# A change to a kernel

A Trainium2 kernel in raw Bass. Each change is traced through the code before it is run; then its result is given, and at the end why.

## The inputs

From the reference program:

~~~python
D_MODEL = 1024
BATCH = 1
SEQ = 2048
DEPTH = 1
DEC_BATCH = 8
DEC_SEQ = 8
PAST_LEN = 16384
PAGE_SIZE = 128
N_META = 16
HEAD_DIM = 64
ATT_HEADS = D_MODEL // HEAD_DIM
KV_HEADS = ATT_HEADS // 4
GQA_GROUP = ATT_HEADS // KV_HEADS
ATT_WIDTH = ATT_HEADS * HEAD_DIM
KV_WIDTH = KV_HEADS * HEAD_DIM
WINDOW = 128
ATT_SCALE = HEAD_DIM ** -0.5
ML_HEADS = 4
ML_WIDTH = D_MODEL
ML_DHEAD = ML_WIDTH // ML_HEADS
CHUNK = 128
ROPE_THETA = 10000.0
RMS_EPS = 1e-6
IN_WIDTHS = (ATT_WIDTH, KV_WIDTH, KV_WIDTH, ATT_WIDTH, ML_WIDTH, ML_WIDTH, ML_WIDTH, ML_WIDTH, ML_WIDTH, ML_HEADS, ML_HEADS, D_MODEL, D_MODEL)
N_IN = sum(IN_WIDTHS)
F_GATE_OFF = sum(IN_WIDTHS[:10])
kernel_name = "hybrid_swa_sink_mlstm_gated_merge_step"
_drawn_inputs = setup_inputs
def setup_inputs(seed: int = 0) -> dict:
    key = jax.random.key(seed)
    ks = jax.random.split(key, 20)
    f32 = jnp.float32
    x_prompt = jax.random.normal(ks[0], (BATCH, SEQ, D_MODEL), f32)
    x_sample = jax.random.normal(ks[1], (DEC_BATCH, DEC_SEQ, D_MODEL), f32)
    cache_win_k = jax.random.normal(ks[2], (DEPTH, DEC_BATCH, WINDOW, KV_HEADS, HEAD_DIM), f32)
    cache_win_v = jax.random.normal(ks[3], (DEPTH, DEC_BATCH, WINDOW, KV_HEADS, HEAD_DIM), f32)
    cache_meta_k = jax.random.normal(ks[4], (DEPTH, DEC_BATCH, N_META, KV_HEADS, HEAD_DIM), f32)
    cache_meta_v = jax.random.normal(ks[5], (DEPTH, DEC_BATCH, N_META, KV_HEADS, HEAD_DIM), f32)
    state_C = 0.05 * jax.random.normal(ks[6], (DEPTH, DEC_BATCH, ML_HEADS, ML_DHEAD, ML_DHEAD), f32)
    state_n = 0.1 * jnp.abs(jax.random.normal(ks[7], (DEPTH, DEC_BATCH, ML_HEADS, ML_DHEAD), f32))
    state_m = jax.random.normal(ks[8], (DEPTH, DEC_BATCH, ML_HEADS), f32)
    meta_tokens = jax.random.normal(ks[9], (N_META, D_MODEL), f32)
    g_pre = 1.0 + 0.05 * jax.random.normal(ks[10], (DEPTH, D_MODEL), f32)
    w_in = jax.random.normal(ks[11], (DEPTH, D_MODEL, N_IN), f32) * (D_MODEL ** -0.5)
    b_in = 0.02 * jax.random.normal(ks[12], (DEPTH, N_IN), f32)
    b_in = b_in.at[:, F_GATE_OFF:F_GATE_OFF + ML_HEADS].add(jnp.linspace(3.0, 6.0, ML_HEADS, dtype=f32))
    sinks = 0.5 * jax.random.normal(ks[13], (DEPTH, ATT_HEADS), f32)
    w_pa = jax.random.normal(ks[14], (DEPTH, ATT_WIDTH, D_MODEL), f32) * (ATT_WIDTH ** -0.5)
    w_pb = jax.random.normal(ks[15], (DEPTH, ML_WIDTH, D_MODEL), f32) * (ML_WIDTH ** -0.5)
    w_out = jax.random.normal(ks[16], (DEPTH, D_MODEL, D_MODEL), f32) * (D_MODEL ** -0.5)
    g_post = 1.0 + 0.05 * jax.random.normal(ks[17], (DEPTH, D_MODEL), f32)
    return {"x_prompt": x_prompt, "x_sample": x_sample,
            "cache_win_k": cache_win_k, "cache_win_v": cache_win_v,
            "cache_meta_k": cache_meta_k, "cache_meta_v": cache_meta_v,
            "state_C": state_C, "state_n": state_n, "state_m": state_m,
            "meta_tokens": meta_tokens, "g_pre": g_pre, "w_in": w_in, "b_in": b_in, "sinks": sinks,
            "w_pa": w_pa, "w_pb": w_pb, "w_out": w_out, "g_post": g_post}
def setup_inputs(seed=0):
    import zlib
    import numpy as np
    out = dict(_drawn_inputs(seed))
    spreads = {}
    factors = {'sinks': 8.0}
    for name, (base, spread) in spreads.items():
        noise = np.random.default_rng([zlib.crc32(name.encode()), seed]).standard_normal(out[name].shape)
        drawn = base * np.exp(spread * noise) if base else spread * noise
        out[name] = __import__('jax').numpy.asarray(drawn.astype(out[name].dtype))
    for name, factor in factors.items():
        out[name] = (out[name] * factor).astype(out[name].dtype)
    return out
~~~

## The kernel

This version passes the check below. Parts that the changes do not touch are left out, as marked.

~~~python
from contextlib import ExitStack
import numpy as np
import concourse.bass as bass
from concourse import mybir
F32 = mybir.dt.float32
F32R = mybir.dt.float32r
ACT = mybir.ActivationFunctionType
ALU = mybir.AluOpType
AX_X = mybir.AxisListType.X
P = 128
D = 1024
KT = D // P
# ... lines 13 to 20 left out
KVH = 4
# ... lines 22 to 26 left out
MD = 256
# ... lines 28 to 42 left out
C_IF = C_ZM + D
C_GA = C_IF + 2 * MH
C_GB = C_GA + D
# ... lines 46 to 150 left out
    slot = staged(k, c)
# ... lines 152 to 180 left out
def prelude(nc, k):
    with ExitStack() as ctx:
# ... lines 183 to 186 left out
        def sem(name):
            return k.sem(name)
# ... lines 189 to 366 left out
        def _(dve):
# ... lines 368 to 433 left out
            link(V.memset(k.vaug[:, :, MD:MD + 1], 1.0))
# ... lines 435 to 527 left out
def mlstm(nc, k):
    A, B, C = 0, 2 * MD, 4 * MD
    with ExitStack() as ctx:
# ... lines 531 to 534 left out
        def sem(name):
            return k.sem(name)
# ... lines 537 to 540 left out
        to = sb("ml_to", [P, MD])
# ... lines 542 to 549 left out
        wqk = sb("ml_wqk", [P, P])
# ... lines 551 to 561 left out
        p_s, p_n, p_u = pb("ml_ps"), pb("ml_pn"), [pb("ml_pu0"), pb("ml_pu1")]
        proj_a, proj_b, proj_c = sem("proj_a"), sem("proj_b"), sem("proj_c")
        qk_ready, vo_ready, z_ready = sem("qk_ready"), sem("vo_ready"), sem("z_ready")
# ... lines 565 to 569 left out
        kw_ready, n_done, u_done, um_done = sem("kw_ready"), sem("n_done"), sem("u_done"), sem("um_done")
# ... lines 571 to 591 left out
        def prepared(n):
            unit, part = (n - 1) // 3, (n - 1) % 3
            if n < 1 or unit >= N_PASS * KH:
                return ()
            return range(N_PAIR * unit + 2 * part, N_PAIR * unit + (2, 4, 7)[part])
        def split_plan(h, t, part):
# ... lines 598 to 601 left out
            return [((proj_a, proj_b, proj_c)[c // 4], NT * (h + 1), k.ML[h] + 10 + c)
                    for c in plan.get((t, part), ()) if c < chunks]
        def load_bias(eng, h):
            for i, c in enumerate((C_QM, C_KM, C_VM, C_OM, C_ZM)):
                eng.dma_start(bias[:, h % 2, i * MD:(i + 1) * MD],
                              k.b_in[0:1, c + h * MD:c + (h + 1) * MD].to_broadcast([P, MD])).then_inc(bias_in[h % 2], 16)
        @block.sync
        def _(sp):
            load_bias(sp, 0)
# ... lines 611 to 621 left out
            def store_prep(c):
                unit = c // N_PAIR
                sp.wait_ge(prep_lo, c + 1)
                sp.dma_start(k.w_split[unit // KH, PREP[c % N_PAIR], :, :, unit % KH, :],
                             prep_split[:, c % 2].bitcast(F32)).then_inc(prep_out[c % 2], 16)
            load_prep(0)
            def slot(h, t, n, u, half):
                if isinstance(t, int) and t == 0:
                    if h + 1 < MH:
                        if h >= 1:
                            sp.wait_ge(z_ready, NT * h)
                        load_bias(sp, h + 1)
# ... lines 634 to 637 left out
                for c in prepared(n - 1):
                    store_prep(c)
                    if c % N_PAIR == N_PAIR - 1 and c + 1 < N_PAIR * N_PASS * KH:
                        load_prep(c // N_PAIR + 1)
# ... lines 642 to 681 left out
            for s in prep_out:
                sp.wait_ge(s, 16 * N_PAIR * N_PASS * KH // 2)
        @block.scalar
        def _(act):
# ... lines 686 to 724 left out
            def splits(h, t, part):
                for block_free, count, c in split_plan(h, t, part):
# ... lines 727 to 734 left out
        def _(pool):
# ... lines 736 to 749 left out
            def prepare(c):
                G = nc.gpsimd
                unit, i = c // N_PAIR, c % N_PAIR
# ... lines 753 to 758 left out
                elif slot == T3:
# ... lines 760 to 764 left out
                elif slot == T4:
# ... lines 766 to 776 left out
        def _(dve):
# ... lines 778 to 780 left out
            def evict_a(h, n):
                dve.wait_ge(bias_in[h % 2], 80 * (h // 2 + 1))
                dve.wait_ge(proj_a, n + 1)
# ... lines 784 to 787 left out
            def evict_b(h, n, u):
                dve.wait_ge(proj_b, n + 1)
# ... lines 790 to 792 left out
                V.tensor_tensor(k.vaug[:, u, 0:MD], p_b[:, 0:MD], bias[:, h % 2, B:B + MD], ALU.add)
                V.tensor_tensor(o[:, u], p_b[:, MD:2 * MD], bias[:, h % 2, B + MD:C], ALU.add).then_inc(vo_ready, 1)
            def evict_c(h, n, u):
                dve.wait_ge(proj_c, n + 1)
                V.tensor_tensor(z[:, u], p_c[:, 0:MD], bias[:, h % 2, C:C + MD], ALU.add).then_inc(z_ready, 1)
            evict_a(0, 0)
            evict_b(0, 0, 0)
            evict_c(0, 0, 0)
            def slot(h, t, n, u, half):
                tile0 = isinstance(t, int) and t == 0
                last = isinstance(t, int) and t == NPT
                more = not (last and h == MH - 1)
                hn = h + 1 if last else h
                tc = bass.ds(t, 1)
                if more:
                    evict_a(hn, n + 1)
# ... lines 809 to 811 left out
                if not is_first(n, 1):
                    dve.wait_ge(n_done, n)
                    dve.wait_ge(wexp_ready, n)
                V.tensor_tensor(qat[:, :, :], qkt[:, 0:JD, :], rows[:, u, 1, :].unsqueeze(1).to_broadcast([P, JD, P]),
                                ALU.mult).then_inc(qat_ready, 1)
                V.scalar_tensor_tensor(out=wlog[:, :], in0=rows[:, u, 0, :], scalar=k.g_col[:, h, tc],
                                       in1=k.lmask[:, 0 if tile0 else 1, :], op0=ALU.add,
                                       op1=ALU.min).then_inc(wlog_ready, 1)
                if tile0:
                    dve.wait_ge(qat_ready, n + 1)
                    dve.wait_ge(qz_clear, 1)
                    V.tensor_copy(own_rows, qat[:, :, S0:P].rearrange("p j (b t) -> p b j t", t=DT)).then_inc(qz_ready, 1)
                    if h:
                        dve.wait_ge(nout_ready, 2 * (h - 1) + 1)
                    V.tensor_copy(cs[:, :, :, MD], n0_head(h)).then_inc(ncol_ready, 1)
                if more:
                    evict_b(hn, n + 1, 1 - u)
                dve.wait_ge(tanh_ready, n + 1)
                V.scalar_tensor_tensor(out=zo[:, :], in0=to[:, :], scalar=1.0, in1=z[:, u], op0=ALU.add,
                                       op1=ALU.mult).then_inc(zo_ready, 1)
                dve.wait_ge(s_done, n + 1)
                dve.wait_ge(wexp_ready, n + 1)
                V.scalar_tensor_tensor(out=wqk[:, :], in0=p_s[:, 2 * P:3 * P], scalar=MD ** -0.5, in1=wexp[:, :],
                                       op0=ALU.mult, op1=ALU.mult).then_inc(wqk_ready, 1)
                dve.wait_ge(zo_ready, n + 1)
# ... lines 837 to 844 stand in the diff
                    dve.wait_ge(um_done, h + 1)
# ... lines 846 to 851 stand in the diff
                dve.wait_ge(den_step, 3 * n + 1)
                V.tensor_tensor(den[:, 1:2], p_n[:, MD:MD + 1], den[:, 0:1], ALU.max).then_inc(den_step, 1)
                dve.wait_ge(den_step, 3 * n + 2)
                V.reciprocal(den[:, 2:3], den[:, 1:2]).then_inc(den_step, 1)
                dve.wait_ge(den_step, 3 * n + 3)
                dve.wait_ge(gate_ready, n + 1)
                if not is_first(n, 1):
                    dve.wait_ge(y_tr, n)
                V.scalar_tensor_tensor(out=y[:, :], in0=p_n[:, 0:MD], scalar=den[:, 2:3], in1=gate[:, :],
                                       op0=ALU.mult, op1=ALU.mult).then_inc(y_ready, 1)
                if tile0:
                    for b in range(NB):
                        c = NB * h + b
                        for j in range(JD):
                            dve.wait_ge(us_done if j else us_half, c + 1)
                            V.scalar_tensor_tensor(out=cs[:, b, j, :], in0=cs[:, b, j, :],
                                                   scalar=k.al_smp[:, b, h:h + 1], in1=p_u[j][:, 0:MD + 1],
                                                   op0=ALU.mult, op1=ALU.add).then_inc(cs_ready if j else cs_half, 1)
                    dve.wait_ge(cs_half, NB * (h + 1))
                    dve.wait_ge(cs_ready, NB * (h + 1))
                    V.tensor_copy(nout_head(h), cs[:, :, :, MD]).then_inc(nout_ready, 1)
# ... lines 873 to 888 left out
            def splits(h, t, part):
                for block_free, count, c in split_plan(h, t, part):
# ... lines 891 to 896 left out
        def _(pe):
# ... lines 898 to 910 left out
            def block_a(h, n, u, new, between=None):
                proj_ab(h, n, u, p_a, A, 2 * MD, proj_a, qk_ready, 4 if new else None, between)
            def block_b(h, n, u, new, between=None):
                proj_ab(h, n, u, p_b, B, 2 * MD, proj_b, vo_ready, 8 if new else None, between)
# ... lines 915 to 925 left out
            def slot(h, t, n, u, half):
                tile0 = isinstance(t, int) and t == 0
                last = isinstance(t, int) and t == NPT
                more = not (last and h == MH - 1)
                hn = h + 1 if last else h
                if more:
                    block_a(hn, n + 1, 1 - u, last, (lambda j: state_updates(h, j)) if t == 1 else None)
                if t == 1:
                    pe.sem_inc(u_done, 1)
                if not is_first(n, 1):
                    y_transposed(n - 1)
                    pe.wait_ge(qkt_ready, n)
                pe.wait_ge(qk_ready, n + 1)
                for j in range(2 * JD):
                    q = T.transpose(p_t[:, j * P:(j + 1) * P], qk[:, j * P:(j + 1) * P], k.ident[:, :])
                q.then_inc(qk_tr, 1)
                if more:
                    block_b(hn, n + 1, 1 - u, last, (lambda j: sample_rows(h, n, j - 3)) if tile0 else None)
                pe.wait_ge(qkt_ready, n + 1)
                if not is_first(n, 1):
                    pe.wait_ge(wqk_ready, n)
# ... lines 947 to 952 stand in the diff
                    block_c(hn, n + 1, 1 - u, last, (lambda j: sample_rows(h, n, 5 + j) if j < 3 else None) if tile0 else None)
                pe.wait_ge(wqk_ready, n + 1)
                pe.wait_ge(vo_ready, n + 1)
                if not is_first(n, 1):
                    pe.wait_ge(y_ready, n)
                if tile0:
                    mixed_tile(h, n, u)
                    return
                pe.wait_ge(qat_ready, n + 1)
                pe.wait_ge(c_ready, n)
                for j in range(JD):
                    T.matmul(p_n[:, 0:MD + 1], qat[:, j, :], cn[:, h % 2, j, :], start=(j == 0), stop=False)
                T.matmul(p_n[:, 0:MD + 1], wqk[:, :], k.vaug[:, u, :], start=False, stop=True).then_inc(n_done, 1)
                pe.wait_ge(kw_ready, n + 1)
                pe.wait_ge(cs_ready, NB * (h + 1))
                for j in range(JD):
                    q = T.matmul(p_u[j][:, 0:MD + 1], kw[:, j * P:(j + 1) * P], k.vaug[:, u, :], start=True, stop=True)
                q.then_inc(u_done, 1)
            def sample_rows(h, n, b):
                if not 0 <= b < NB:
                    return
                if b == 0:
                    pe.wait_ge(qz_ready, h + 1)
                    pe.wait_ge(ncol_ready, h + 1)
                    pe.wait_ge(cs_in, 16 * NB * (h + 1))
                    if h:
                        pe.wait_ge(y_ready, n)
# ... lines 980 to 988 stand in the diff
                for j in range(JD):
# ... lines 990 to 995 stand in the diff
                pe.wait_ge(kwz_ready, c + 1)
                for j in range(JD):
                    if b == 0:
                        pe.wait_ge(c_ready, n + 1)
                    else:
                        pe.wait_ge(cs_ready if j else cs_half, c)
                    T.matmul(p_u[j][:, 0:MD + 1], kwz[S0:P, b, j * P:(j + 1) * P], k.vaug[S0:P, n % 2, :],
                             start=True, stop=True).then_inc(us_done if j else us_half, 1)
            all_steps(MH, slot)
            pe.wait_ge(y_ready, last_n + 1)
            pe.wait_ge(yt_ready, last_n)
            for j in range(JD):
                q = T.transpose(p_c[:, MD + j * P:MD + (j + 1) * P], y[:, j * P:(j + 1) * P], k.ident[:, :])
            q.then_inc(y_tr, 1)
            pe.wait_ge(qkt_ready, last_n + 1)
            pe.wait_ge(nout_ready, 2 * MH)
            for j in range(JD):
                q = T.transpose(p_t[0:NB * MH + MH, j * P:(j + 1) * P], nout[:, j, :], k.ident[:, :])
            q.then_inc(n_tr, 1)
def attention(nc, k):
# ... lines 1016 to 1019 left out
    with ExitStack() as ctx:
# ... lines 1021 to 1024 left out
        def sem(name):
            return k.sem("at_" + name)
# ... lines 1027 to 1081 left out
        proj_a, proj_b = sem("proj_a"), sem("proj_b")
# ... lines 1083 to 1093 left out
        waited, early_in = sem("waited"), sem("early_in")
# ... lines 1095 to 1097 left out
        last_m = KVH * NT - 1
# ... lines 1099 to 1104 left out
        def _(sp):
            def load_bias(a):
                for c, width, at in ((C_QA, W, QC), (C_KA, HD, KC), (C_VA, HD, VC), (C_ZA, W, ZC)):
                    src = k.b_in[0:1, c + a * width:c + (a + 1) * width]
                    sp.dma_start(bias[:, a % 2, at:at + width], src.to_broadcast([P, width])).then_inc(bias_in, 16)
            load_bias(0)
# ... lines 1111 to 1124 left out
            sp.dma_start(perm[:, :, :, :], k.c_perm).then_inc(cache_in, 16)
            def y_dram(a, t):
                if isinstance(t, int):
                    return k.y_t[t, :, JD * a:JD * (a + 1), :]
                return k.y_t[bass.ds(t, 1), :, JD * a:JD * (a + 1), :].rearrange("o p j n -> (o p) j n")
            def slot(a, t, m, u, half):
                nxt = isinstance(t, int) and t >= NPT - 1
                load_h(sp, k, BASE + m + 2, u, t - (NPT - 1) + (a + 1) // KVH if nxt else t + 2, True)
                if isinstance(t, int) and t == 0 and a + 1 < KVH:
                    sp.wait_ge(z_ready, m + 1)
                    sp.wait_ge(qkv_ready, m + 1)
                    load_bias(a + 1)
                if isinstance(t, int) and t == 0 and a + 1 < KVH:
                    for c in range(STG):
                        load_chunk(sp, k, k.AT[a] + 5 + c)
                if not is_first(m, 1):
                    prev = (a - 1, NPT) if isinstance(t, int) and t == 0 else (a, t - 1)
                    sp.wait_ge(yt_ready, m)
                    sp.dma_start(y_dram(*prev), yt[:, 1 - u]).then_inc(y_out[1 - u], 16)
                if isinstance(t, int) and t == 0 and a + 1 == KVH:
                    sp.wait_ge(k.w_lo_ready, len(k.chunks))
# ... lines 1146 to 1152 stand in the diff
                    sp.wait_ge(kvo_ready, 4 * a + 2)
                    for j, (om, osm) in enumerate(((k.o_p_mk, k.o_s_wk), (k.o_p_mv, k.o_s_wv))):
                        sp.dma_start(om[0, 0, :, a], kvo[0:NMETA, j]).then_inc(kv_out, 16)
                        for b in range(NB):
                            sp.dma_start(osm[0, b, WIN - DT:, a], kvo[S0 + DT * b:S0 + DT * (b + 1), j]).then_inc(kv_out, 16)
                    if a + 1 < KVH:
                        load_chunk(sp, k, k.AT[a] + 5 + STG)
                if isinstance(t, int) and t == NPT:
                    sp.wait_ge(kvo_ready, 4 * a + 4)
                    for j, o in enumerate((k.o_p_wk, k.o_p_wv)):
                        sp.dma_start(o[0, 0, :, a], kvo[:, j]).then_inc(kv_out, 16)
# ... lines 1164 to 1175 stand in the diff
        def _(pool):
            nc.gpsimd.memset(vs[:, :, :], 0.0).then_inc(setup, 1)
            nc.gpsimd.memset(kt[:, :], 0.0).then_inc(setup, 1)
            nc.gpsimd.memset(smm[:, :, :], 0.0).then_inc(setup, 1)
            pool.wait_ge(setup, 3)
            def keep_v(a, t, m, u):
                pool.wait_ge(qkv_ready, m + 1)
                if not is_first(m, 1):
                    pool.wait_ge(o_done, m)
                if isinstance(m, int) and m % NT == 0 and m:
                    pool.wait_ge(kvo_ready, 4 * a)
                v = qkv[:, VC:ZC]
                nc.gpsimd.tensor_tensor(vs[:, key_slot(a, u), :], v, k.ones[:, 0:HD], ALU.mult).then_inc(v_ready, 1)
            keep_v(0, 0, 0, 0)
            def slot(a, t, m, u, half):
                last = isinstance(t, int) and t == NPT
                tile0 = isinstance(t, int) and t == 0
                if not (is_last(t) and a == KVH - 1):
                    pool_split_h(nc, k, BASE + m + 2, u, (proj_a, m + 1))
                if tile0 or last:
# ... lines 1196 to 1206 left out
        def _(act):
            def slot(a, t, m, u, half):
                tile0 = isinstance(t, int) and t == 0
# ... lines 1210 to 1214 left out
                if not (is_last(t) and a == KVH - 1):
                    act_split_h(nc, k, BASE + m + 2, u, 16 * ((BASE // 2) + half + 2), (proj_a, m + 1))
# ... lines 1217 to 1220 left out
                if not tile0:
# ... lines 1222 to 1241 left out
                if tile0:
                    samples(a)
                    splits(a, t)
            def splits(a, t):
                if isinstance(t, int) and t in (0, NPT - 1) and a + 1 < KVH:
                    if t == 0:
                        act.wait_ge(proj_a, NT * a + 1)
# ... lines 1249 to 1269 left out
            act.wait_ge(y_tr, last_m + 1)
            act.wait_ge(y_out[last_m % 2], 16 * (last_m // 2))
            nc.scalar.activation(yt[:, last_m % 2], p_b[:, W:2 * W].rearrange("p (j c) -> p j c", c=P),
                                 ACT.Copy, scale=0.5).then_inc(yt_ready, 1)
        @block.vector
        def _(dve):
            V = nc.vector
            def evict_a(a, m):
                dve.wait_ge(proj_a, m + 1)
# ... lines 1279 to 1309 left out
            def evict_z(a, m, u):
                dve.wait_ge(bias_in, 64 * (a + 1))
                dve.wait_ge(proj_b, m + 1)
# ... lines 1313 to 1325 left out
            def slot(a, t, m, u, half):
                tile0 = isinstance(t, int) and t == 0
                last = isinstance(t, int) and t == NPT
                more = not (last and a == KVH - 1)
# ... lines 1330 to 1336 left out
                if tile0:
                    V.tensor_copy(kt[:, 0:NMETA], p_t[:, 2 * P:2 * P + NMETA])
                V.tensor_copy(kt[:, NMETA + ks * P:NMETA + (ks + 1) * P], p_t[:, 2 * P:3 * P]).then_inc(kt_ready, 1)
                if not tile0:
                    splits(a, t)
                if tile0:
# ... lines 1343 to 1360 left out
                if tile0:
# ... lines 1362 to 1366 left out
                if more:
# ... lines 1368 to 1375 left out
                if tile0:
# ... lines 1377 to 1388 left out
                if more:
# ... lines 1390 to 1397 left out
                if tile0:
# ... lines 1399 to 1438 left out
        def _(pe):
# ... lines 1440 to 1446 left out
            def block_b(a, m, u, new):
# ... lines 1448 to 1451 left out
                project(nc, p_b[:, 0:W], k.h_hi[:, u], k.h_lo[:, u], k, attn_base(a) + ZC, W).then_inc(proj_b, 1)
            def block_a(a, m, u):
                ready(a, m, u, qkv_ready)
                project(nc, p_a[:, 0:ZC], k.h_hi[:, u], k.h_lo[:, u], k, attn_base(a), ZC).then_inc(proj_a, 1)
# ... lines 1456 to 1463 left out
            def slot(a, t, m, u, half):
                tile0 = isinstance(t, int) and t == 0
                last = isinstance(t, int) and t == NPT
                more = not (last and a == KVH - 1)
                an = a + 1 if last else a
                pe.wait_ge(rot_ready, 2 * m + 2)
                if not is_first(m, 1):
                    pe.wait_ge(kt_ready, m)
                    pe.wait_ge(pt_ready, (GRP + 1) * m)
                    pe.wait_ge(smp_dve, DVE_N * (a if tile0 else a + 1))
# ... lines 1474 to 1477 left out
                if more:
# ... lines 1479 to 1487 left out
                if tile0:
# ... lines 1489 to 1491 left out
                if more:
                    block_a(an, m + 1, 1 - u)
                if not is_first(m, 1):
                    pe.wait_ge(y_ready, m)
                    if more:
# ... lines 1497 to 1501 left out
                if tile0:
# ... lines 1503 to 1509 left out
                for g in range(GRP):
                    pe.wait_ge(pt_ready, (GRP + 1) * m + g + 1)
                    o = p_o[:, g * HD:(g + 1) * HD]
                    T.matmul(o, pt[:, g, 0:P], vs[:, 0, :], start=(g == 0), stop=False,
                             skip_group_check=True)
                    T.matmul(o, pt[:, g, P:2 * P], vs[:, 1, :], start=False, stop=False, skip_group_check=True)
                pe.wait_ge(pt_ready, (GRP + 1) * (m + 1))
                last_o = T.matmul(p_o[:, 0:W], ptm[:, :], vm[:, a % 2, :], start=False, stop=True, skip_group_check=True)
                last_o.then_inc(o_done, 1)
                if tile0:
                    samples(a, m, u)
            def samples(a, m, u):
# ... lines 1522 to 1549 left out
                for i in range(2):
# ... lines 1551 to 1553 left out
                    T.matmul(o[:, cols], spt[:, i, P:2 * P], vmeta[:, kc], start=True, stop=False, skip_group_check=True)
                    T.matmul(o[:, cols], spt[:, i, 2 * P:], vs[:, key_slot(a, m % 2), :], start=False, stop=False,
                             skip_group_check=True)
                    for b in range(4):
                        q = T.matmul(o[32 * b:32 * b + 32, cols], spt[:, i, 32 * b:32 * b + 32],
                                     vwin[:, 4 * i + b, kc], start=False, stop=(b == 3), skip_group_check=True)
# ... lines 1560 to 1562 left out
                    for i in range(2):
                        q = T.matmul(p_s[0][:, g * HD:(g + 1) * HD], perm[:, i, g, :], os[:, i, :], start=(i == 0),
                                     stop=(i == 1))
                q.then_inc(smp_pe, 1)
            run_steps(pe, KVH, slot)
            pe.wait_ge(y_ready, last_m + 1)
            pe.wait_ge(yt_ready, last_m)
            y_transposed(last_m)
LW = 512
KH = KT // 2
NA = 4
N_PASS = 5
GA, PA, GB, PB, OUT = range(N_PASS)
N_ITEM = 1 + NPT // 2
N_PAIR_ITEMS = N_ITEM - 1
N_SINGLE, N_PAIR = 4, 7
N_PROD = N_SINGLE + N_PAIR * N_PAIR_ITEMS
Q_ALL = N_PASS * N_PROD
G_ALL = N_PASS * N_ITEM
B11, T1, T2, B21, T3, B22, T4 = range(7)
PREP = (B11, T1, B21, T3, B22, T2, T4)
# ... lines 1584 to 1589 stand in the diff
RAW_OF = {B11: R11, T1: R11, T2: R11, B21: R21, T3: R12, B22: R22, T4: R21}
SINGLE_SLOT = (T3, B22, B11, B21)
P1, P5, P6, P2, P7, P3, P4 = range(7)
STORING = (GA, PA, GB, OUT)
SCALING = (PA, PB, OUT)
GATING = (GA, GB)
def place(q):
    s, j = q // N_PROD, q % N_PROD
    i = min(j // N_PAIR, N_PAIR_ITEMS)
    return s, i, j - N_PAIR * i
def first_product(g):
    return g // N_ITEM * N_PROD + N_PAIR * (g % N_ITEM)
def is_single(g):
    return g % N_ITEM == N_PAIR_ITEMS
def begins(q):
    if 0 <= q < Q_ALL:
        s, i, j = place(q)
        return N_ITEM * s + i if j == 0 else None
    return G_ALL if q == Q_ALL else None
def pairs_before(g):
    return g - g // N_ITEM
# ... lines 1611 to 1621 left out
def block_slots():
    at, spare = [list(range(N_PAIR))], [N_PAIR, N_PAIR + 1]
    for s in range(1, N_PASS):
        old = at[-1]
        at.append([old[FORMER[b]] if b in FORMER else spare[(B11, T1).index(b)] for b in range(N_PAIR)])
        spare = [old[B11], old[B21]]
    return at
SLOT_AT = block_slots()
# ... lines 1630 to 1632 left out
    if slot in SINGLE_SLOT:
# ... lines 1634 to 1636 left out
    if slot in FORMER:
        return last_use(s - 1, FORMER[slot])
    return last_use(s - 2, (B11, B21)[(B11, T1).index(slot)]) if s > 1 else None
def load_count(s, slot):
    at = SLOT_AT[s][slot]
    return (64 if at == 6 else 32) * sum(SLOT_AT[r].count(at) for r in range(1, s + 1))
def load_begins(s, slot, part):
    if slot in FORMER:
        return first_product(N_ITEM * s) + LOAD_AT[slot][part]
    return first_product(N_ITEM * (s - 1) + 2) + 2 * (slot == T1) + part
def load_block(eng, k, s, slot, part, w_rest, landed):
    at = SLOT_AT[s][slot]
    src, rows = k.w_split[s, slot, :, part], slice(KH * part, KH * (part + 1))
    if at == 6:
        for i in range(2):
            eng.dma_start(k.w_all[:, i, rows, 2 * LW:W_COLS].bitcast(F32),
                          src[:, :, i * (LW // 2):(i + 1) * (LW // 2)]).then_inc(landed, 16)
    elif 2 <= at < 6:
        eng.dma_start(k.w_all[:, at % 2, rows, (at // 2 - 1) * LW:(at // 2) * LW].bitcast(F32), src).then_inc(landed, 16)
    else:
        eng.dma_start((k.w_early[:, at, part] if at < 2 else w_rest[:, at - 7, part]).bitcast(F32), src).then_inc(landed, 16)
def tail(nc, k):
    with ExitStack() as ctx:
# ... lines 1660 to 1663 left out
        def sem(name):
            return k.sem("tl_" + name)
        w_rest = sb("w", [P, 2, 2, KH, LW], F32R)
        raw = [k.h_raw, sb("raw", [P, 2, KT, P])]
        sums = sb("sums", [P, 4, KH, P])
        t1 = sb("t1", [P, LW])
        u2 = sb("u2", [P, LW])
        p5 = sb("p5", [P, LW])
        p7 = sb("p7", [P, LW])
        c = sb("c", [P, 2, D])
        e = sb("e", [P, 4, D])
        bias = sb("bias", [P, D + LW])
        small = sb("small", [P, 8])
        eps, ss, sd, rstd = small[:, 0:1], small[:, 1:3], small[:, 3:5], small[:, 5:7]
        db = bias[:, D:]
        mt = bias[:, 0:D].rearrange("p (j n) -> p j n", n=P)
        gpost, junk = e[:, 2], e[:, 3]
        c_single = e[:, 2]
        bank_x, bank_y, bank_z = [pb("x0"), pb("x1")], [pb("y0"), pb("y1")], [pb("z0"), pb("z1")]
        bank_t = [pb("t0"), pb("t1")]
        w_in = [sem(f"w_in{i}") for i in range(N_SLOT)]
        raw_in = [sem("raw_in0"), sem("raw_in1")]
        sums_ready, a_hi, a_lo, prod = sem("sums_ready"), sem("a_hi"), sem("a_lo"), sem("prod")
# ... lines 1687 to 1692 stand in the diff
        tanh_ready = [sem("tanh0"), sem("tanh1")]
        merged = [sem("merged0"), sem("merged1")]
        mt_tr, mt_ready, mt_out = sem("mt_tr"), sem("mt_ready"), [sem("mt_out0"), sem("mt_out1")]
        bias_in, db_ready, gpost_in, eps_set = sem("bias_in"), sem("db_ready"), sem("gpost_in"), sem("eps_set")
        ss_ready, sd_ready, rstd_ready, normed = sem("ss_ready"), sem("sd_ready"), sem("rstd_ready"), sem("normed")
        block = ctx.enter_context(nc.Block())
        def raw_block(g, row, half):
            return raw[g % 2][:, row, half * KH:(half + 1) * KH, :]
        def raw_count(g):
            return 16 * (g // 2 + g % 2)
        def a_part(q, part):
            return k.a_all[:, part, RING[q % NA]]
        def w_row(at, part, t):
            if at < 2:
                return k.w_early[:, at, part, t, :]
            if at < 6:
                return k.w_all[:, at % 2, KH * part + t, (at // 2 - 1) * LW:(at // 2) * LW]
            if at == 6:
                return k.w_all[:, :, KH * part + t, 2 * LW:W_COLS]
            return w_rest[:, at - 7, part, t, :]
# ... lines 1713 to 1733 left out
            if row == 1 or g // N_ITEM <= PB:
                return g - 2 if is_single(g - 1) else g - 1
            return g - 1
        def c_free(eng, g, row):
            if is_single(g) and g // N_ITEM < PB:
                if g > N_ITEM:
                    wait_stored(eng, g - N_ITEM, row)
                return
            h = row_before(g, row)
            if h < 0:
                return
            if h // N_ITEM == OUT:
                eng.wait_ge(scaled[row], row_uses(SCALING, h, row))
            elif h // N_ITEM in STORING:
                wait_stored(eng, h, row)
            else:
                eng.wait_ge(mt_tr, row_order(h, row) + 1)
        @block.sync
        def _(sp):
            def load_weights(s, slot, part):
# ... lines 1754 to 1759 stand in the diff
                    for y_out in k.at_y_out:
                        sp.wait_ge(y_out, 16 * KVH * NT // 2)
                if s == OUT:
                    sp.wait_ge(mt_out[0], 16 * (row_order(g, n - 1) + 1))
                    sp.wait_ge(mt_out[1], 16 * (row_order(g, n - 1) + 1))
                src = (k.h_t[t:t + n], k.y_t[t:t + n, :, 0:KT], k.h_t[t:t + n], k.y_t[t:t + n, :, KT:2 * KT],
                       k.m_t[t:t + n])[s]
                sp.dma_start(raw[g % 2][:, 0:n], src.rearrange("a p j n -> p a j n")).then_inc(raw_in[g % 2], 16)
            def load_bias(col):
                sp.dma_start(bias[:, 0:D], k.b_in[0:1, col:col + D].to_broadcast([P, D])).then_inc(bias_in, 16)
            def load_e(g, row):
                s, t, n = g // N_ITEM, tile_rows(g)[row], row_uses(SCALING, g, row)
                if s == OUT and g % N_ITEM:
                    wait_stored(sp, g - 1, row)
                elif n > 1:
                    sp.wait_ge(scaled[row], n - 1)
                if s == OUT:
                    if t == 0:
                        sp.dma_start(e[S0:P, 0], k.x_sample.rearrange("b t d -> (b t) d")).then_inc(e_in[0], 16)
                    else:
# ... lines 1780 to 1788 left out
                sp.dma_start(e[:, 2 + row], k.pa_t[tile_rows(g)[row]]).then_inc(e_in[2 + row], 16)
            def store(g, row):
                s, t = g // N_ITEM, tile_rows(g)[row]
                if s in GATING:
                    sp.wait_ge(tanh_ready[row], row_uses(GATING, g, row))
                    sp.dma_start((k.ga_t if s == GA else k.gb_t)[t], c_row(g, row)).then_inc(stored(g, row), 16)
                elif s == PB:
                    for j in range(2):
                        sp.wait_ge(mt_ready, 2 * row_order(g, row) + j + 1)
                        sp.dma_start(k.m_t[t, :, j * KH:(j + 1) * KH], mt[:, j * KH:(j + 1) * KH]).then_inc(mt_out[j], 16)
                else:
                    sp.wait_ge(scaled[row], row_uses(SCALING, g, row))
                    if s == PA:
                        sp.dma_start(k.pa_t[t], c_row(g, row)).then_inc(stored(g, row), 16)
                    elif t == 0:
                        sp.dma_start(k.o_y_s.rearrange("b t d -> (b t) d"), e[S0:P, row]).then_inc(c_out[row], 16)
                    else:
                        sp.dma_start(k.o_y_p[0, (t - 1) * P:t * P], e[:, row]).then_inc(c_out[row], 16)
            def begun(q):
                g = begins(q)
                return g if g is not None and 0 < g < G_ALL else None
# ... lines 1810 to 1817 stand in the diff
                        for part in range(2):
                            if q == load_begins(s, slot, part):
                                load_weights(s, slot, part)
                g = begun(q + 3)
                if g is not None and g + 1 < G_ALL:
                    sp.wait_ge(a_lo, split_count(first_product(g)))
                    load_raw(g + 1)
                if q == first_product(N_ITEM * PA + 1):
                    sp.wait_ge(c21_ready, N_PAIR_ITEMS)
                    sp.wait_ge(u2b_ready, N_PAIR_ITEMS)
                    sp.wait_ge(c11_ready, N_ITEM)
                    sp.wait_ge(c12_ready, N_ITEM)
                    load_bias(C_GB)
                if q == first_product(N_ITEM * OUT) + 2:
                    sp.wait_ge(merged[0], N_ITEM)
                    sp.dma_start(gpost, k.g_post.to_broadcast([P, D])).then_inc(gpost_in, 16)
                g = begun(q + 6)
                if g is not None and g // N_ITEM in (PA, PB) and g % N_ITEM == 0:
                    load_e(g, 0)
                g = begun(q)
                if g is not None and (g // N_ITEM in (PA, PB) and g % N_ITEM or g == N_ITEM * OUT):
# ... lines 1839 to 2158 left out
                    g = begins(q - 1 - 2 * row)
                    if g and row < len(tile_rows(g - 1)) and (g - 1) // N_ITEM == OUT:
                        norm_row(g - 1, row)
        @block.tensor
        def _(pe):
            T = nc.tensor
            def transposes(g, row):
                pe.wait_ge(merged[row], row_uses((PB,), g, row))
                if row_order(g, row):
                    pe.wait_ge(mt_ready, 2 * row_order(g, row))
                for j in range(KT):
                    last = T.transpose(bank_t[j // KH][:, (j % KH) * P:(j % KH + 1) * P], c[:, row, j * P:(j + 1) * P],
                                       k.ident[:, :])
                last.then_inc(mt_tr, 1)
            def bank_of(bank, at):
                return bank[:, :].rearrange("p (c n) -> p c n", c=2) if at == 6 else bank[:, :]
            def product(q):
                s, i, j = place(q)
                g = N_ITEM * s + i
                par, m = g % 2, pairs_before(g)
                slot = SINGLE_SLOT[j] if is_single(g) else j
# ... lines 2180 to 2187 stand in the diff
                    bank, fresh = (bank_z if j < 2 else bank_x)[par], j in (0, 2)
                    if j == 0:
                        pe.wait_ge(c12_ready, g - 1)
                    if j == 2:
                        pe.wait_ge(c11_ready, g - 1)
                else:
                    bank = {P1: bank_x, P2: bank_x, P5: bank_z, P3: bank_z, P6: bank_y, P7: bank_y, P4: bank_y}[j][par]
                    fresh = j in (P1, P5, P6, P7)
                    if j == P1 and g > 1:
                        pe.wait_ge(c11_ready, g - 1)
                    elif j == P5 and g > 1:
                        pe.wait_ge(c12_ready, g - 1)
                    elif j == P6 and g > 0 and pairs_before(g - 1) > 0:
                        pe.wait_ge(c21_ready, pairs_before(g - 1))
                    elif j == P2:
                        pe.wait_ge(t1_ready, m + 1)
                    elif j == P7:
                        pe.wait_ge(u2_ready, m + 1)
                    elif j == P3:
                        pe.wait_ge(p5_ready, m + 1)
                    elif j == P4:
                        pe.wait_ge(p7_ready, m + 1)
                for t in range(KH):
                    hi, lo = a_part(q, 0)[:, t, :], a_part(q, 1)[:, t, :]
                    T.matmul(bank_of(bank, at), hi, w_row(at, 0, t), start=fresh and t == 0, stop=False,
                             skip_group_check=True)
                    T.matmul(bank_of(bank, at), hi, w_row(at, 1, t), start=False, stop=False, skip_group_check=True)
                    last = T.matmul(bank_of(bank, at), lo, w_row(at, 0, t), start=False, stop=t == KH - 1,
                                    skip_group_check=True)
# ... lines 2217 to 2219 left out
                for row in range(2):
                    g = begins(q - 1 - 2 * row)
                    if g and row < len(tile_rows(g - 1)) and (g - 1) // N_ITEM == PB:
                        transposes(g - 1, row)
def hybrid_layer(nc, k):
    with ExitStack() as ctx:
        def sb(name, shape, dt=F32):
            return ctx.enter_context(nc.sbuf_tensor(name, shape, dt))
        def sem(name):
            return ctx.enter_context(nc.semaphore(name))
        k.sem = sem
        k.chunks, k.ML, k.AT = all_chunks()
        k.landed, slot_total = [], [0] * (2 * STG)
        for c, (m, _, _) in enumerate(k.chunks):
            slot_total[stage_slot(k, c)] += 32 if m == "kv" else 16
            k.landed.append(slot_total[stage_slot(k, c)])
        k.h_t = nc.dram_tensor("h_t", [NT, P, KT, P], F32).ap()
        k.y_t = nc.dram_tensor("y_t", [NT, P, 2 * KT, P], F32).ap()
        k.rows_t = nc.dram_tensor("rows_t", [MH * NT, 2, P], F32).ap()
        k.ga_t = nc.dram_tensor("ga_t", [NT, P, D], F32).ap()
# ... lines 2240 to 2246 stand in the diff
        k.ident = sb("ident", [P, P])
        with nc.sbuf_tensor("stage", [P, STG, KT, P], F32) as k.stage, nc.sbuf_tensor("prep_raw", [P, 4, LW], F32) as k.prep_raw:
            pass
        k.w_early = sb("w_early", [P, 2, 2, KH, LW], F32R)
        k.w_all = sb("w_all", [P, 2, KT, W_COLS], F32R)
        k.w_hi, k.w_lo = k.w_all[:, 0], k.w_all[:, 1]
        k.h_raw = sb("h_raw", [P, 2, KT, P])
        k.a_all = sb("a_all", [P, 2, NA, KH, P], F32R)
        k.h_hi = k.a_all[:, 0].rearrange("p (u i) j n -> p u (i j) n", u=2)
        k.h_lo = k.a_all[:, 1].rearrange("p (u i) j n -> p u (i j) n", u=2)
        k.stage_landed = [sem(f"stage_landed{i}") for i in range(2 * STG)]
        k.w_hi_ready = sem("w_hi_ready")
        k.w_lo_ready = sem("w_lo_ready")
        k.h_in = [sem("h_in0"), sem("h_in1")]
        k.h_hi_ready = sem("h_hi_ready")
        k.h_lo_ready = sem("h_lo_ready")
        k.ones_set = sem("ones_set")
        mixers(nc, k)
        nc.clear_and_free_semaphores(k.mixer_sems)
        nc.all_engine_barrier()
        tail(nc, k)
def scan_and_mlstm(nc, k):
    with ExitStack() as ctx:
# ... lines 2270 to 2279 left out
        k.vaug = sb("vaug", [P, 2, MD + 1])
# ... lines 2281 to 2292 left out
    k.sem = mixer_sem
# ... lines 2294 to 2299 left out
    k.sem = stage_sem
_INS = ["x_prompt", "x_sample", "cache_win_k", "cache_win_v", "cache_meta_k", "cache_meta_v", "state_C", "state_n",
        "state_m", "meta_tokens", "g_pre", "w_in", "b_in", "sinks", "w_pa", "w_pb", "w_out", "g_post"]
_OUTS = [("y_p", (1, SEQ, D)), ("y_s", (NB, DT, D)), ("p_wk", (1, 1, WIN, KVH, HD)), ("p_wv", (1, 1, WIN, KVH, HD)),
         ("p_mk", (1, 1, NMETA, KVH, HD)), ("p_mv", (1, 1, NMETA, KVH, HD)), ("p_c", (1, 1, MH, MD, MD)),
         ("p_n", (1, 1, MH, MD)), ("p_m", (1, 1, MH)), ("s_wk", (1, NB, WIN, KVH, HD)), ("s_wv", (1, NB, WIN, KVH, HD)),
         ("s_c", (1, NB, MH, MD, MD)), ("s_n", (1, NB, MH, MD)), ("s_m", (1, NB, MH))]
class Shared:
    def __init__(self, ins, outs):
# ... lines 2309 to 2327 left out
        self.o_p_mv, self.o_p_c, self.o_p_n, self.o_p_m, self.o_s_wk = (
            outs["p_mv"], outs["p_c"], outs["p_n"], outs["p_m"], outs["s_wk"])
# ... lines 2330 to 2346 left out
~~~

## The check

Each version is built for the chip and then run in the instruction-level simulator with its race detector on. The run must end, and the outputs must be finite and agree with the reference within bounds. A version can fail by a data race, a semaphore race, a deadlock, NaN or inf, wrong values, a read of memory that it has not written, or a refusal by the build. The simulator fills memory that was never written with NaN and refuses most reads of bytes that still belong to an earlier tile. The race detector takes semaphore waits and drains, with what follows from them, as order. Queue order serves between TensorE's matmuls and transposes, except in the row-tile case below; on another engine it does not order a compute instruction's write after an earlier compute instruction's read, whatever the distance. It also counts as data races, when nothing orders them, two engines on one PSUM bank and 32-partition quadrant, reads included; two matmuls from different row tiles of one tiling mode into one bank and quadrant; and two Pool instructions in which different Q7 cores both read or both write the same 16 partitions, the cores being counted from each operand's start partition. A wait on an engine's compute instruction covers its earlier compute instructions. Most reads of SBUF or PSUM bytes last written under another tensor's name are refused, padding included.

## Change 1, to the kernel above

~~~diff
--- before.py
+++ after.py
@@ -837,8 +837,6 @@
                 V.scalar_tensor_tensor(out=gate[:, :], in0=tz[:, :], scalar=1.0, in1=zo[:, :], op0=ALU.add,
                                        op1=ALU.mult).then_inc(gate_ready, 1)
                 splits(h, t, "c")
-                if more:
-                    evict_c(hn, n + 1, 1 - u)
                 if tile0:
                     if h >= 2:
                         dve.wait_ge(c_out, 16 * (h - 1))
@@ -846,6 +844,8 @@
                     for j in range(JD):
                         q = V.tensor_copy(cn[:, h % 2, j, :], p_u[j][:, 0:MD + 1])
                     q.then_inc(c_ready, 1)
+                if more:
+                    evict_c(hn, n + 1, 1 - u)
                 dve.wait_ge(n_done, n + 1)
                 V.tensor_scalar(den[:, 0:1], p_n[:, MD:MD + 1], -1.0, k.em_col[:, h, tc], ALU.mult,
                                 ALU.max).then_inc(den_step, 1)
@@ -947,6 +947,8 @@
                 for j in range(JD):
                     q = T.matmul(p_s[:, 2 * P:3 * P], qkt[:, JD + j, :], qkt[:, j, :], start=(j == 0), stop=(j == JD - 1))
                 q.then_inc(s_done, 1)
+                if tile0:
+                    meta_state(h, n, u)
                 if more:
                     if not is_first(n, 1):
                         pe.wait_ge(yt_ready, n)
@@ -980,9 +982,8 @@
                 for j in range(JD):
                     T.matmul(p_n[S0:P, 0:MD + 1] if b or j else p_n[:, 0:MD + 1], qz_rows(b, j), cs[:, b, j, :], start=(b == 0 and j == 0), stop=False,
                              skip_group_check=True)
-            def mixed_tile(h, n, u):
-                T.matmul(p_n[:, 0:MD + 1], wqk[:, :], k.vaug[:, u, :], start=False, stop=True,
-                         skip_group_check=True).then_inc(n_done, 1)
+            def meta_state(h, n, u):
+                pe.wait_ge(vo_ready, n + 1)
                 pe.wait_ge(kw_ready, n + 1)
                 if h >= 1:
                     pe.wait_ge(c_ready, n)
@@ -990,6 +991,9 @@
                     q = T.matmul(p_u[j][:, 0:MD + 1], kw[0:NMETA, j * P:(j + 1) * P], k.vaug[0:NMETA, u, :],
                                  start=True, stop=True)
                 q.then_inc(um_done, 1)
+            def mixed_tile(h, n, u):
+                T.matmul(p_n[:, 0:MD + 1], wqk[:, :], k.vaug[:, u, :], start=False, stop=True,
+                         skip_group_check=True).then_inc(n_done, 1)
             def state_updates(h, b):
                 c, n = NB * h + b, NT * h
                 pe.wait_ge(n_done, n + 1)
@@ -1146,7 +1150,7 @@
                     sp.wait_ge(k.w_hi_ready, len(k.chunks))
                     sp.wait_ge(proj_a, m)
                     sp.wait_ge(proj_b, m)
-                    for slot in range(4):
+                    for slot in range(N_EARLY):
                         for part in range(2):
                             load_block(sp, k, 0, slot, part, None, early_in)
                 if isinstance(t, int) and t == 0:
@@ -1164,12 +1168,7 @@
             run_steps(sp, KVH, slot)
             sp.wait_ge(yt_ready, last_m + 1)
             sp.dma_start(y_dram(KVH - 1, NPT), yt[:, last_m % 2]).then_inc(y_out[last_m % 2], 16)
-            sp.wait_ge(proj_a, last_m + 1)
-            sp.wait_ge(proj_b, last_m + 1)
-            for slot in range(4, N_PAIR):
-                for part in range(2):
-                    load_block(sp, k, 0, slot, part, None, k.late_in)
-            sp.wait_ge(early_in, 32 * 4)
+            sp.wait_ge(early_in, 32 * N_EARLY)
             sp.wait_ge(k.h_lo_ready, (MH + KVH) * NT + 1)
             sp.wait_ge(k.h_in[1], 16 * ((MH + KVH) * NT // 2 + 1))
         @block.gpsimd
@@ -1584,6 +1583,7 @@
 FORMER = {T2: T1, B21: T2, T3: T4, B22: T3, T4: B22}
 LOAD_AT = {T2: (-9, -8), B21: (-6, -4), T3: (-3, -2), B22: (-1, 0), T4: (2, 3)}
 N_SLOT = 9
+N_EARLY = 4
 RING = (0, 2, 3, 1)
 SPLIT_BEFORE = (0, 3)
 R11, R12, R21, R22 = range(4)
@@ -1687,6 +1687,7 @@
         t1_ready, u2_ready, u2b_ready = sem("t1_ready"), sem("u2_ready"), sem("u2b_ready")
         p5_ready, p7_ready, s5_ready = sem("p5_ready"), sem("p7_ready"), sem("s5_ready")
         c11_ready, c12_ready, c21_ready, c22_ready = sem("c11"), sem("c12"), sem("c21"), sem("c22")
+        late_in = {slot: sem(f"late_in{slot}") for slot in (T3, B22, T4)}
         c_out, single_out = [sem("c_out0"), sem("c_out1")], sem("single_out")
         e_in = [sem(f"e_in{i}") for i in range(4)]
         scaled = [sem("scaled0"), sem("scaled1")]
@@ -1754,6 +1755,9 @@
                 if freed_by(s, slot) is not None:
                     sp.wait_ge(prod, freed_by(s, slot))
                 load_block(sp, k, s, slot, part, w_rest, w_in[SLOT_AT[s][slot]])
+            def load_late(slot):
+                for part in range(2):
+                    load_block(sp, k, 0, slot, part, w_rest, late_in[slot])
             def load_raw(g):
                 s, t, n = g // N_ITEM, tile_rows(g)[0], len(tile_rows(g))
                 if g == N_ITEM * PA:
@@ -1810,8 +1814,11 @@
             def ended(q, row):
                 g = begins(q)
                 return g - 1 if g and row < len(tile_rows(g - 1)) else None
+            load_bias(C_GA)
+            load_late(T3)
             load_raw(1)
-            load_bias(C_GA)
+            load_late(B22)
+            load_late(T4)
             for q in range(Q_ALL + 8):
                 for s in range(1, N_PASS):
                     for slot in range(N_PAIR):
@@ -2180,8 +2187,8 @@
                 at = SLOT_AT[s][slot]
                 if i == 0 and s:
                     pe.wait_ge(w_in[at], load_count(s, slot))
-                if q in range(4, N_PAIR):
-                    pe.wait_ge(k.late_in, (32, 64, 128)[q - 4])
+                if q in range(N_EARLY, N_PAIR):
+                    pe.wait_ge(late_in[q], 64 if SLOT_AT[0][q] == 6 else 32)
                 if q not in SPLIT_BEFORE:
                     pe.wait_ge(a_lo, split_count(q + 1))
                 if is_single(g):
@@ -2240,7 +2247,6 @@
         k.gb_t = nc.dram_tensor("gb_t", [NT, P, D], F32).ap()
         k.pa_t = nc.dram_tensor("pa_t", [NT, P, D], F32).ap()
         k.m_t = nc.dram_tensor("m_t", [NT, P, KT, P], F32).ap()
-        k.late_in = sem("late_in")
         k.at_y_out, k.at_kv_out = [sem("at_y_out0"), sem("at_y_out1")], sem("at_kv_out")
         k.w_split = nc.dram_tensor("w_split", [N_PASS, N_PAIR, P, 2, KH, LW], F32).ap()
         k.weights = (k.w_in[:, C_GA:C_GA + D], k.w_pa, k.w_in[:, C_GB:C_GB + D], k.w_pb, k.w_out)
~~~

### Trace

1. Hunks, in order.
   - mlstm DVE: `evict_c` moves below the `um_done` wait and the copy of `p_u` into `cn` (`c_ready`).
   - mlstm PE: `meta_state` is called in tile 0 after `s_done`, ahead of `block_c`. It takes the `p_u` half of `mixed_tile` and adds a `vo_ready` wait.
   - attention SP: `range(4)` becomes `range(N_EARLY)`. The loads of slots 4 to 6 and the waits `proj_a`, `proj_b` at `last_m + 1` go.
   - constants: `N_EARLY = 4`.
   - tail: `late_in`, three semaphores; `load_late`; start order bias, T3, raw 1, B22, T4.
   - tail PE: the wait becomes `late_in[q]`. `k.late_in` is deleted.

2. Does DVE now wait in a cycle with PE in tile 0? Take h=0, n=0. DVE reaches `dve.wait_ge(um_done, 1)` before `evict_c`, which waits `proj_c` 2. PE issues QK into `p_s` (`s_done` 1), then `meta_state` (`um_done` 1), then `block_c`, whose end raises `proj_c` to 2. So `um_done` comes before `proj_c` on PE and the two DVE waits have the same order. Had only the DVE part moved, PE would still reach `um_done` without `evict_c`; with both moved it comes sooner.

3. What does `meta_state` wait for? `vo_ready` n+1 was raised by `evict_b(hn, n + 1, ...)` of slot n-1, or by `evict_b(0, 0, 0)` for n=0. `c_ready` n, for h>=1, counts one step per earlier tile, and p_u's preceding matmuls (`u_done` at the end of slot n-1) are already queued, so its source is not behind the new place. For h=1 with NT=17, n is 17. `kw_ready` n+1 has its producer in left-out lines. Its printed inputs are of tile n: in the printed lines `kw` is read by `meta_state` in tile 0 and by the `u_done` matmuls elsewhere. PE's earlier output for tile n, `qk_tr` and `s_done`, is already issued. No printed line makes that producer depend on `block_c` of n+1 or on `n_done` n+1. The unseen line carries some risk, no finding.

4. Can DVE be stuck earlier than `um_done`? Before it stand `tanh_ready`, `zo_ready`, `s_done` n+1, `wexp_ready` and the gate input, all for tile n. z of tile n was evicted in slot n-1. `c_out` 16*(h-1), for h>=2, concerns a store of an older head. PE's sample rows inside `block_b` wait for `qz_ready`, `ncol_ready` h+1, both raised by DVE before `evict_b`, and `y_ready` n, from slot n-1. None of these needs `evict_c` of this slot.

5. Is p_u overwritten early? `meta_state` starts both banks with `start=True`. For h=0 nothing was there. For h>=1 `c_ready` n covers the last DVE read; DVE's sample updates of head h-1 lie earlier on DVE than that increment. The next writers are `state_updates` with `kwz[S0:P]`, another row tile into the same bank. They wait `c_ready` n+1 for b=0, raised by the DVE copy, which followed `um_done`. The two writes are ordered through that chain.

6. Does the earlier matmul disturb p_n's open accumulation group? Sample rows open p_n with `start` at b=0, before `meta_state`, and continue in `block_c`. The Trainium skill's PSUM page says a start clears bits only in the bank it writes; p_u0 and p_u1 are separate banks. `p_n`'s closing matmul still comes last with `n_done`. `kw` and `vaug[0:NMETA, u]` are the same operands as before, ready by the two waits.

7. Who relied on the old place of the DVE `proj_c` wait? The `cn[:, h % 2]` write used to follow it. Its older readers outside DVE are PE matmuls of head h-2, whose `n_done` DVE has waited for, and the store behind `c_out`. `den` and `y` still come after `evict_c`, so `y_ready` n+1 still covers the p_c read ahead of the next y transposes into p_c. `evict_c` writes `z[:, 1 - u]`; its last reader on DVE, `zo` of slot n-1, is covered by `dve.wait_ge(zo_ready, n + 1)`. In other tiles the block between is skipped and the order is the same.

8. `kw` reuse: the next tile's `kw` may be written once `u_done` reaches n+1, and that is `pe.sem_inc` in slot t=1, later than both `meta_state` and `um_done`. `state_updates(h, j)` precedes it and needs `c_ready` n+1. PE waits there on DVE, which by then has gone through `um_done`, so an earlier read only widens the gap.

9. Attention SP. `early_in` gets 4 slots x 2 parts x 16 = 128, and the wait is `32 * N_EARLY` = 128. The removed waits guarded the writes to w_all slots 4, 5, 6 against the last projections. Those writes now stand behind `nc.all_engine_barrier()`. The last projections were also consumed by DVE (`proj_a`, `proj_b`) and precede `y_tr`, then `yt_ready` last_m+1, which SP still waits for. Nothing else printed used the removed waits: the final y store was issued before them.

10. Sources and targets of `load_late`. `SLOT_AT[0]` is 0..6, so T3, B22, T4 = 4, 5, 6 go to w_all[:, 0, ., LW:2LW], w_all[:, 1, same], and the columns 2*LW to W_COLS. None overlaps slots 0 to 3. Their contents come from `w_split[0]`, whose stores mlstm's SP waits for with `prep_out`. `w_rest` is passed but not indexed.

11. Counts. Slots 4 and 5: two parts x 16 = 32. Slot 6: two parts x two halves x 16 = 64. PE waits 32, 32, 64 at q = 4, 5, 6, where i=0 and slot=j=q. Each semaphore has one load group, so no partial count can be met by another DMA. Later tiles of pass 0 read behind PE's own wait, the single tile included.

12. Pass 1 reuse: T3 goes to place 6, B22 to 4, T4 to 5, each after `prod` at the former block's last use. PE had waited `late_in` before those products, so the two DMA writes are ordered. `load_count` sums from r=1, untouched by the new semaphores.

13. Start order: `load_bias(C_GA)` has no wait and raises the same `bias_in`. `load_raw(1)` now follows it on SP, with `raw_in[1]` unchanged. The late DMAs have no wait, so SP cannot block. Were buffers of attention still being read by DMA when bias or raw is written? Both were written at tail start with no more order before the change, since the removed waits concerned PE only.

14. Names: `late_in` in tail is a dict built from globals and read by nested SP and PE functions. `N_EARLY` is a global read at call time. One persistent semaphore goes and three come after the mixers' are freed, a small growth. Printed lines leave no other use of `k.late_in`.

15. Weighing. No fault is found. The riskiest new access is the tail's DMA into w_all, closed by the barrier and by `late_in[q]`. The remaining doubt is the unseen producer of `kw_ready`; if it needed something after `block_c`, a hang would be met first. The forecast is that the version will pass.

Verdict before the run: it passes the check (chance of passing: 84 in 100).

### Result

The version passed the check. It also gave the right result on a Trainium2 chip.

## Why change 1 passed

A near version failed with a semaphore race:

~~~text
SemaphoreRace: PE (I-23747) waits for semaphore $143 tl_late_in >= 32, which can be met by SP (I-18966) (incremented it to 16), SP (I-18967) (incremented it to 32) and also by SP (I-18973) (incremented it to 112), SP (I-18974) (incremented it to 128): on hardware the wait may pass after either.
~~~

From that version to this one:

~~~diff
--- before.py
+++ after.py
@@ -1688,5 +1688,5 @@
         p5_ready, p7_ready, s5_ready = sem("p5_ready"), sem("p7_ready"), sem("s5_ready")
         c11_ready, c12_ready, c21_ready, c22_ready = sem("c11"), sem("c12"), sem("c21"), sem("c22")
-        late_in = sem("late_in")
+        late_in = {slot: sem(f"late_in{slot}") for slot in (T3, B22, T4)}
         c_out, single_out = [sem("c_out0"), sem("c_out1")], sem("single_out")
         e_in = [sem(f"e_in{i}") for i in range(4)]
@@ -1758,5 +1758,5 @@
             def load_late(slot):
                 for part in range(2):
-                    load_block(sp, k, 0, slot, part, w_rest, late_in)
+                    load_block(sp, k, 0, slot, part, w_rest, late_in[slot])
             def load_raw(g):
                 s, t, n = g // N_ITEM, tile_rows(g)[0], len(tile_rows(g))
@@ -2189,5 +2189,5 @@
                     pe.wait_ge(w_in[at], load_count(s, slot))
                 if q in range(N_EARLY, N_PAIR):
-                    pe.wait_ge(late_in, (32, 64, 128)[q - N_EARLY])
+                    pe.wait_ge(late_in[q], 64 if SLOT_AT[0][q] == 6 else 32)
                 if q not in SPLIT_BEFORE:
                     pe.wait_ge(a_lo, split_count(q + 1))
~~~

The easiest place to break was the arrival of the three late weight blocks. They are now loaded in the tail while TensorE starts its products. For slot T3 the product waits on `late_in[q]`, with the count `64 if SLOT_AT[0][q] == 6 else 32`. T3 and B22 each add two DMAs x 16 = 32, and T4 adds four x 16 = 64. Each wait therefore needs its whole group, and no other DMA can fill it.

The near version had one `late_in` and waits of `(32, 64, 128)`. In its message, `tl_late_in >= 32` is met by SP I-18966 and I-18967 (16, 32), likely T3's parts, and also by I-18973 and I-18974 (112, 128), likely two of T4's DMAs. DMAs need not complete in issue order. The Trainium skill's DMA page says that DMAs in flight on one semaphore can fill each other's count, so the product could read a block that has not landed.

The earlier passing kernel used the same three counts on `k.late_in`. There `load_bias(C_GA)` came after the late loads on SP, and DVE waits for its `bias_in` ahead of the `t1_ready` that PE waits for at q = 3, likely what the detector took as order. Here `load_bias(C_GA)` comes before them.

The mLSTM move holds because PE raises `um_done` before `block_c`, and DVE waits in that order. `c_ready` orders the p_u writes.

The trace in hindsight. The forecast was right. Step 11 decided it: 32, 32 and 64 on three semaphores, "no partial count can be met by another DMA", the very fault of the near version. Step 3 left open the producer of `kw_ready`, step 4 the gate input, and step 8 rested on an unseen guard of `kw` by `u_done`; the pass settles that none of them hangs or races in the simulator, and the chip run gave the right result. Step 9 rested on the barrier for the late writes into `w_all`, and the detector raised nothing there.

To carry over. When DMA loads move to where their consumer runs, check that each wait needs the full count of every DMA on its semaphore that the waiting engine does not already know complete and that is ordered neither after the wait nor after the increments that the wait counts. Stepped thresholds on a shared semaphore do not identify which block has landed when its DMAs are not so ordered.
